# A change to a kernel

A Trainium2 kernel in raw Bass. Each change is traced through the code before it is run; then its result is given, and at the end why.

## The inputs

From the reference program:

~~~python
D_MODEL = 1024
BATCH = 1
SEQ = 512
DEPTH = 1
DEC_BATCH = 8
DEC_SEQ = 8
PAST_LEN = 4096
PAGE_SIZE = 128
MIX_WIDTH = D_MODEL
SB_HEAD_DIM = 64
SB_WIDTH = MIX_WIDTH // 2
SB_HEADS = SB_WIDTH // SB_HEAD_DIM
SB_SCALE = SB_HEAD_DIM ** -0.5
SB_BIAS_INIT = -7.0
CONV_CH = MIX_WIDTH - SB_WIDTH
CONV_GROUP_DIM = 64
CONV_GROUPS = CONV_CH // CONV_GROUP_DIM
CONV_K = 3
IN_WIDTH = 3 * SB_WIDTH + 3 * CONV_CH
N_MEM = 256
CA_HEADS = 4
CA_HEAD_DIM = 128
CA_WIDTH = CA_HEADS * CA_HEAD_DIM
CA_SCALE = CA_HEAD_DIM ** -0.5
D_FF = ((8 * D_MODEL // 3 + 255) // 256) * 256
BLOCK_Q = 128
EPS = 1e-6
kernel_name = "hymba_stickbreak_shortconv_decode_step"
~~~

The reference program's inputs, by name, type and shape:

~~~text
x_prompt: float32 [1, 512, 1024]
x_sample: float32 [8, 8, 1024]
mem_prompt: float32 [1, 256, 1024]
cache_sb_k: float32 [1, 320, 128, 8, 64]
cache_sb_v: float32 [1, 320, 128, 8, 64]
cache_mem_k: float32 [1, 8, 256, 4, 128]
cache_mem_v: float32 [1, 8, 256, 4, 128]
state_conv: float32 [1, 8, 2, 512]
page_table: int32 [8, 32]
g_mix: float32 [1, 1024]
w_in: float32 [1, 1024, 3072]
sb_bias: float32 [1, 8]
w_conv: float32 [1, 3, 512]
g_attn_out: float32 [1, 512]
g_conv_out: float32 [1, 512]
w_out: float32 [1, 1024, 1024]
g_mem: float32 [1, 1024]
g_ca: float32 [1, 1024]
w_cq: float32 [1, 1024, 512]
w_ck: float32 [1, 1024, 512]
w_cv: float32 [1, 1024, 512]
w_co: float32 [1, 512, 1024]
g_ffn: float32 [1, 1024]
w_gate: float32 [1, 1024, 2816]
w_up: float32 [1, 1024, 2816]
w_down: float32 [1, 2816, 1024]
g_final: float32 [1024]
~~~

## The kernel

This version passes the check below. Parts that the changes do not touch are left out, as marked.

~~~python
from contextlib import ExitStack
import numpy as np
import concourse.bass as bass
from concourse import mybir
F32 = mybir.dt.float32
F32R = mybir.dt.float32r
I32 = mybir.dt.int32
ALU = mybir.AluOpType
ACT = mybir.ActivationFunctionType
AX = mybir.AxisListType
P = 128
D = 1024
KD = D // P
SEQ = 512
NB = SEQ // P
BS, TS = 8, 8
NS = BS * TS
T = SEQ + NS
HALF = T // 2
HEADS, HD = 8, 64
HP = HEADS * HD // P
CH = 512
# ... lines 23 to 37 left out
G_MIX, G_MEM, G_CA, G_FFN, G_FIN, G_ATT, G_CONV, W_CONV, NVEC = 0, 8, 16, 24, 32, 40, 44, 48, 60
C_ID, C_SMASK, C_CMASK, C_SEL, NCONST = 0, 128, 384, 512, 640
def hybrid_layer(nc, x_p, x_s, mem, ck, cv, cmk, cmv, st_conv, ptab, g_mix, w_in, sb_bias, w_conv,
# ... lines 41 to 44 left out
    with ctx:
# ... lines 46 to 56 left out
        def sem(name):
            return ctx.enter_context(nc.semaphore(name))
        R_X, R_H, R_P = region(KD * T * 4), region(2 * KD * T * 4), region(24 * T * 4)
        R_W, R_M, R_K = region(6 * 8192), region(16384), region(8192)
        R_V, R_C, R_R = region(14336), region(4096), region(2304 + 1024 + 1024 + 320)
        xT = at("xT", [KD, T], R_X)
        h_hi = at("h_hi", [KD, T], R_H, F32R)
        h_lo = at("h_lo", [KD, T], R_H + KD * T * 4, F32R)
        pT = at("pT", [24, T], R_P)
# ... lines 66 to 68 left out
        rstd = at("rstd", [T], R_R)
# ... lines 70 to 72 left out
        x_sq = at("x_sq", [D], R_P + 38912)
        x_dg = at("x_dg", [5, P], R_P + 43008)
        x_tok = at("x_tok", [5, D], R_P + 18432)
        WS_PLACE = ((0, 1, R_H + 18432), (1, 3, R_H + 24576), (3, 5, R_W + 16384), (5, 8, R_P))
        w_s = [at(f"w_s{a}", [b - a, 3 * CH], off) for a, b, off in WS_PLACE]
        xg_s = at("xg_s", [KD, NS], R_P + 20 * T * 4)
        q_rows = at("q_rows", [CH], R_P + 21 * T * 4)
        ks_rows = at("ks_rows", [CH], R_P + 22 * T * 4)
# ... lines 81 to 89 left out
        v_tok = at("v_tok", [5, CH], R_V)
        k_rows = at("k_rows", [NB, CH], R_H + 24576)
        T_Q, T_K, T_A, T_B, T_C, T_U = 0, 4, 8, 12, 16, 20
# ... lines 93 to 146 left out
        ident = cc[:, C_ID:C_ID + P]
        cvec = at("cvec", [NVEC], R_C + 2560)
        ones = at("ones", [P], R_C + 2816)
        cst = at("cst", [8], R_C + 3328)
        bias_p = at("bias_p", [2, HEADS], R_C + 3360)
        bias_s = at("bias_s", [2], R_C + 3424)
        bias_col = at("bias_col", [1], R_C + 3456)
        bias_dg = at("bias_dg", [HEADS], R_C + 3488)
# ... lines 155 to 157 left out
        x_ss = at("x_ss", [8], R_C + 4032)
        y_r = at("y_r", [5], R_C + 4064)
        ps = ctx.enter_context(nc.psum_tensor("ps", [P, 8, 512], F32))
        def halves(ap):
            return ap.rearrange("p (a b) -> p a b", a=2)
        def tiled(ap, f=P):
            return ap.rearrange("p (a f) -> p a f", f=f)
        def kview(w):
            return w[0].rearrange("(k p) n -> p k n", p=P)
        views = {"inb": kview(w_in)[:, :, T_B * P:], "in": kview(w_in), "ck": kview(w_ck), "cv": kview(w_cv), "out": kview(w_out),
                 "cq": kview(w_cq), "co": kview(w_co), "gate": kview(w_gate), "up": kview(w_up),
                 "down": kview(w_down)}
        STAGES = [("inb", 8, 3), ("in", 8, 3), ("ck", 8, 1), ("cv", 8, 1), ("out", 8, 2), ("cq", 8, 1), ("co", 4, 2),
                  ("gu0", 8, 6), ("down0", 6, 4), ("gu1", 8, 5), ("down1", 5, 4)]
        FF0 = (0, 12)
        NAMES = [name for name, _, _ in STAGES]
        KN = {name: kn for name, kn, _ in STAGES}
        PAIRS = {name: pairs for name, _, pairs in STAGES}
        SLOT0 = {name: sum(2 * p for _, _, p in STAGES[:i]) for i, name in enumerate(NAMES)}
        WS0 = {name: SLOT0[name] - SLOT0["out"] for name in NAMES}
# ... lines 178 to 185 stand in the diff
        s_whi, s_wlo = sem("weights_hi"), sem("weights_lo")
        s_half_hi, s_half_lo = sem("half_slot_hi"), sem("half_slot_lo")
        s_wsl = [sem(f"sample_weights{i}") for i in range(4)]
        s_qkv, s_rs, s_qrows = sem("sample_qkv"), sem("sample_rstd"), sem("sample_q_k_v")
        s_mrow = sem("memory_rows_loaded")
        s_ghi, s_glo, s_gt, s_gf = sem("tile_hi"), sem("tile_lo"), sem("tile_summed"), sem("tile_evacuated")
        s_it, s_ic = sem("rows_transposed"), sem("rows_copied")
        s_csq = sem("conv_squares")
        GEMMS = [n for n in NAMES if n not in FRONT]
        s_tile = {n: sem(f"tile_{n}") for n in GEMMS}
        s_free = {n: sem(f"banks_{n}") for n in GEMMS}
        s_op = {n: sem(f"operand_{n}") for n in ("inb", "ck", "out", "cq", "co", "gu0")}
        s_hi = {n: sem(f"operand_hi_{n}") for n in ("inb", "ck", "out", "cq", "co", "gu0")}
        NORMS = ["inb", "ck", "att", "conv", "cq", "gu0", "fin"]
        s_acc = {n: sem(f"square_added_{n}") for n in ("out", "co", "down1")}
        s_sq = {n: sem(f"squares_{n}") for n in ("inb", "ck", "conv", "att")}
        s_sum = {n: sem(f"sums_{n}") for n in NORMS}
        s_ms = {n: sem(f"meansq_{n}") for n in NORMS}
        s_rt = {n: sem(f"root_{n}") for n in NORMS}
        s_evac = {n: sem(f"evacuated_{n}") for n in ("cq",)}
        s_dve = sem("vector_step")
        s_out, s_kv_out = sem("outputs_stored"), sem("kv_rows_stored")
        s_sig = sem("sigmoid_done")
        s_h, s_hid = sem("hidden_step"), sem("hidden_ready")
        s_y, s_sq_early, s_mix = sem("y_rstd"), sem("early_squares"), sem("mixer_scaled")
        p_ = {n: sem(f"prompt_{n}") for n in ("score", "om", "scan", "weight", "tr",
                                              "copied_a", "copied_d", "out", "out_copied")}
        m_ = {n: sem(f"sample_{n}") for n in ("queries", "k_copied_a", "k_copied_d", "score",
                                              "om", "run", "weight", "tr", "tr_copied", "pv",
                                              "rows", "rows_tr", "rows_copied")}
        s_kp = [sem(f"k_pages{i}") for i in range(4)]
        s_v1 = [sem(f"v_early_pages{i}") for i in range(V1 // 2)]
        s_v2 = [sem(f"v_late_pages{i}") for i in range(V2 // 2)]
        s_ktr, s_vsum = sem("k_page_transposed"), sem("v_page_summed")
        c_ = {n: sem(f"cross_{n}") for n in ("score", "max", "exp", "prob", "tr", "tr_copied", "out", "out_copied",
                                             "queries", "zeroed", "rows", "rows_tr")}
        s_cmk, s_cmv = sem("mem_k_loaded"), [sem("mem_v_loaded0"), sem("mem_v_loaded1")]
# ... lines 223 to 231 left out
        def batch(pairs_):
            a = len(units)
            units.extend(pairs_)
            return range(a, len(units))
        def rows_of(m):
            return P if m < NB else NS
        def to_tokens(src, k0, m, dst):
            r = rows_of(m)
            return [src[:, k0 + j, m * P:m * P + r] for j in range(4)], tiled(dst[0:r, :])
        U_XS = batch([([x_tok[0:NS, NB, (4 * kh + j) * P:(4 * kh + j + 1) * P] for j in range(4)],
                       xT[:, 4 * kh:4 * kh + 4, SEQ:T]) for kh in range(2)])
        U_VEC = batch([([vec_rows[0:NVEC, :]], cvec[:, :].rearrange("p (a f) -> p a f", a=1)),
# ... lines 244 to 251 stand in the diff
                mT[:, 4 * kh:4 * kh + 4, m * P:(m + 1) * P]) for m in range(MT) for kh in range(2)]
        I_MK = [([mkT[:, j, m * P:(m + 1) * P] for j in range(4)], tiled(mk_rows[:, m, :])) for m in range(MT)]
        I_MV = [([mvT[:, j, m * P:(m + 1) * P] for j in range(4)], tiled(mv_tok[:, m, :])) for m in range(MT)]
        I_CS = [([cs[:, j, :] for j in range(4)], cs_rows)]
        ITEMS = {LAST: I_V, LAST + 1: I_K[0:2], LAST + 2: I_K[2:4], LAST + 3: I_M[0:2], LAST + 4: I_M[2:4],
                 LAST + 11: I_MK, CHUNKS - 1: I_CS + I_MV}
        ITEM_BANK = {LAST: (3, 2, 5, 7)}
        FIRST_ITEM = {C: sum(len(v) for k, v in ITEMS.items() if k < C) for C in range(CHUNKS + 1)}
        SLOTS = [("inb", 4, "C", 0), ("inb", 8, "U", 0), ("in", 0, "Q", 0), ("inb", 0, "B", 0), ("in", 4, "K", 0),
                 ("inb", 4, "C", 2), ("inb", 8, "U", 2), ("in", 8, "V", 0), ("inb", 0, "B", 2), ("in", 0, "Q", 2),
# ... lines 262 to 276 left out
        U_SMK = [batch([([smk_tok[b][:, m, j * P:(j + 1) * P] for j in range(4)], smkT[:, b, :, m * P:(m + 1) * P])
# ... lines 278 to 280 left out
        def copied(eng, u):
            eng.wait_ge(s_ev[0], u // 2 + 1)
            eng.wait_ge(s_ev[1], (u + 1) // 2)
        def tr_pe(pe, us):
            for u in us:
                srcs, _ = units[u]
                if u >= 2:
                    pe.wait_ge(s_ev[u % 2], u // 2)
                for j, src in enumerate(srcs):
                    p_in, f = src.shape[0], src.shape[-1]
                    op = nc.tensor.transpose(ps[0:f, 4 + u % 2, j * P:j * P + p_in], src, ident[0:p_in, 0:p_in])
                op.then_inc(s_tr, 1)
        def tr_copy(eng, us, scale=None):
            for u in us:
                srcs, dst = units[u]
                p_in, f = srcs[0].shape[0], srcs[0].shape[-1]
                eng.wait_ge(s_tr, u + 1)
                bank = tiled(ps[0:f, 4 + u % 2, 0:len(srcs) * P])[:, :, 0:p_in]
                c = scale(u) if scale else None
                if eng is nc.vector:
                    op = nc.vector.tensor_copy(dst, bank) if c is None else \
                        nc.vector.tensor_scalar(dst, bank, c, None, ALU.mult)
                else:
                    op = nc.scalar.activation(dst, bank, ACT.Copy, scale=1.0 if c is None else c)
                op.then_inc(s_ev[u % 2], 1)
        def even(us):
            return [u for u in us if u % 2 == 0]
        def odd(us):
            return [u for u in us if u % 2]
        def rms_pe(pe, name, total, n, after=None, bank=6):
            if after:
                pe.wait_ge(s_rt[after], 1)
# ... lines 313 to 318 left out
        def rms_root(act, name, dst, n, feats, bank=6):
            nc.scalar.preload_act_table(ACT.Sqrt)
            act.wait_ge(s_ms[name], 1)
            nc.scalar.activation(halves(dst), ps[:, bank:bank + 2, 0:n // 2], ACT.Sqrt,
                                 bias=cst[:, 0:1], scale=1.0 / feats).then_inc(s_rt[name], 1)
        def rms_inv(dve, name, buf):
            dve.wait_ge(s_rt[name], 1)
            step(dve, nc.vector.reciprocal(buf, buf))
        def hi_parts(act, name, src, g0, tiles, dst0=0):
            for k in tiles:
                scale = 1.0 if g0 is None else cvec[:, g0 + k:g0 + k + 1]
                hi = m_hi if name == "ck" else c_hi if name == "out" and dst0 == 0 else h_hi
                nc.scalar.activation(hi[:, dst0 + k, :], src[:, k, :], ACT.Copy, scale=scale).then_inc(s_hi[name], 1)
# ... lines 332 to 343 left out
        def load_stage(sp, name, grants=()):
            n0, kn = WS0[name], KN[name]
            def body(i, free=True):
                for s in range(2):
                    if free:
                        sp.wait_ge(s_wlo, i * 2 + (n0 + s - 1))
                    if name[:2] == "gu":
                        src = views["gate" if s == 0 else "up"][:, :, bass.ds(i * SLOTW + FF0[int(name[2])] * P, SLOTW)]
                    elif name[:4] == "down":
                        k0 = FF0[int(name[4])] + s * kn
# ... lines 354 to 356 left out
                    sp.dma_start(w_raw[s][:, 0:kn, :], src).then_inc(s_full[s], 16)
# ... lines 358 to 361 left out
        def split_hi(act, name, i, s):
            act.wait_ge(s_full[s], i * 16 + (SLOT0[name] * 8 + 16))
            nc.scalar.activation(w_hi[s][:, 0:KN[name], :], w_raw[s][:, 0:KN[name], :], ACT.Copy).then_inc(s_whi, 1)
# ... lines 365 to 385 left out
        def split_hi_halves(act, name, first, second):
            act.wait_ge(s_full[0], SLOT0[name] * 8 + 16)
            nc.scalar.activation(w_hi[0][:, first, :], w_raw[0][:, first, :], ACT.Copy).then_inc(s_half_hi, 1)
            nc.scalar.activation(w_hi[0][:, second, :], w_raw[0][:, second, :], ACT.Copy).then_inc(s_whi, 1)
# ... lines 390 to 466 left out
        def gemm_out(pe):
# ... lines 468 to 494 left out
            pe.wait_ge(s_rt["att"], 1)
# ... lines 496 to 504 left out
        def k_pages(sp, C):
            for q in range(8):
                if C:
                    sp.wait_ge(s_ktr, 8 * C + q - 7)
# ... lines 509 to 530 left out
        def evac_residual(dve, name, total=None, square=None, scaled=None, next_lo=None):
# ... lines 532 to 535 left out
            def tile(i, j, last=False):
                dve.wait_ge(s_tile[name], i * 4 + (j + 3 if down else j + 1))
                x = tile_of(xT, i * n + j)
                if last and name == "co":
                    next_lo(range(2))
                if name == "out":
                    nc.vector.tensor_tensor(halves(square), pair(2 + j % 2), halves(rstd[:, :]), ALU.mult)\
                        .then_inc(s_mix, 1)
                    dve.wait_ge(s_mix, i * (2 * n) + (2 * j + 1))
                    nc.vector.tensor_tensor(x, x, halves(square), ALU.add).then_inc(s_mix, 1)
                    dve.wait_ge(s_mix, i * (2 * n) + (2 * j + 2))
                nc.vector.tensor_tensor(x, pair(j % 2), x, ALU.add).then_inc(s_free[name], 1)
                if total is not None:
                    if last:
                        next_lo(range(2 if name == "co" else KC, KD))
                    dve.wait_ge(s_free[name], i * n + (j + 3))
                    nc.vector.tensor_tensor(halves(square), x, x, ALU.mult).then_inc(s_acc[name], 1)
                    if scaled is not None:
                        nc.vector.tensor_scalar(tile_of(scaled, i * n + j), x,
                                                cvec[:, bass.ds(i * n + (G_FIN + j), 1)], None, ALU.mult)
                    dve.wait_ge(s_acc[name], i * (2 * n) + (2 * j + 1))
                    nc.vector.tensor_tensor(total[:, :], total[:, :], square[:, :], ALU.add).then_inc(s_acc[name], 1)
                    dve.wait_ge(s_acc[name], i * (2 * n) + (2 * j + 2))
# ... lines 559 to 571 left out
        def cross_exp(act, u):
            act.wait_ge(c_["max"], u + 1)
            for j in range(n_rows(u)):
                z = ps[:, 2 * (u % 2) + j // 2, (j % 2) * NMEM:(j % 2 + 1) * NMEM]
                op = nc.scalar.activation(prob[:, u % 2, j, :], z, ACT.Exp, scale=CA_SCALE,
                                          bias=sm[:, 4 + j:5 + j], accum_out=sm[:, 8 + j:9 + j])
            op.then_inc(c_["exp"], 1)
        def cross_act(act):
# ... lines 580 to 582 left out
            for u in range(UNITS):
# ... lines 584 to 605 left out
                else:
                    nc.scalar.activation(ca_rows[:, :], ps[:, 6 + u % 2, 0:P], ACT.Copy).then_inc(c_["rows"], 1)
# ... lines 608 to 610 left out
                nc.scalar.activation(dst, src, ACT.Copy).then_inc(c_["out_copied"], 1)
        def hidden_dve(dve, half):
# ... lines 613 to 615 left out
            with dve.Fori(0, PAIRS[name]) as i:
# ... lines 617 to 620 left out
                for t in range(2):
# ... lines 622 to 625 left out
                    nc.vector.tensor_tensor(gbuf[:, t, :], gbuf[:, t, :], sbuf_[:, t, :], ALU.mult).then_inc(s_h, 1)
                    dve.wait_ge(s_h, i * 8 + (h0 + 4 * t + 1))
                    nc.vector.tensor_tensor(ubuf[:, t, :], ubuf[:, t, :], gbuf[:, t, :], ALU.mult).then_inc(s_h, 1)
# ... lines 629 to 635 left out
        def cross_queries(dve, gg):
            for b in range(4):
                c0 = SEQ + 32 * gg + 8 * b
                op = nc.vector.tensor_copy(qc[:, b, :, 8 * b:8 * b + 8], caq[:, :, c0:c0 + 8])
            op.then_inc(c_["queries"], 1)
        def cross_max(dve, u):
# ... lines 642 to 648 left out
            nc.vector.tensor_scalar(sm[:, 4:4 + n], sm[:, 0:n], -CA_SCALE, None, ALU.mult).then_inc(c_["max"], 1)
# ... lines 650 to 688 left out
        def cross_pe(pe):
# ... lines 690 to 694 left out
            for u in range(UNITS):
                pe.wait_ge(c_["prob"], u + 1)
                for m in range(MT):
                    for j in range(n_rows(u)):
                        op = nc.tensor.transpose(ps[:, 2 * (u % 2) + m, j * P:(j + 1) * P],
                                                 prob[:, u % 2, j, m * P:(m + 1) * P], ident)
                op.then_inc(c_["tr"], 1)
                if u + 1 < 4:
                    tr_pe(pe, U_SMK[u + 1])
# ... lines 704 to 720 left out
                if u >= CAH:
                    pe.wait_ge(c_["rows"], u - CAH + 1)
                    nc.tensor.transpose(ps[:, 6 + u % 2, P:2 * P], ca_rows[:, :], ident).then_inc(c_["rows_tr"], 1)
                if u + 2 < UNITS:
                    cross_scores(pe, u + 2)
        block = ctx.enter_context(nc.Block())
# ... lines 727 to 733 stand in the diff
            sample_weights(0)
            sample_weights(1)
            sp.dma_start(ptb[0:1, :], ptab.rearrange("(o b) n -> o (b n)", o=1)).then_inc(s_pt, 16)
            sample_weights(2)
            sp.dma_start(cc[:, P:NCONST], shape_consts[:, P:NCONST]).then_inc(s_masks, 16)
            for i in range(2):
                sp.dma_start(x_tok[:, 2 * i:2 * i + 2, :],
                             x_p[0, 2 * i * P:(2 * i + 2) * P].rearrange("(m p) n -> p m n", p=P)).then_inc(s_x[i], 16)
            sample_weights(3)
            sp.wait_ge(s_pt, 16)
            def load_tiles(s):
                if s >= 2:
                    sp.wait_ge(s_gt, 2 * s - 2)
                sp.dma_start(mw_raw[s % 2][:, :, :], slot_source(s)).then_inc(s_full[s % 2], 16)
            load_tiles(0)
            sp.dma_start(m_tok[:, :, :], mem[0].rearrange("(m p) n -> p m n", p=P)).then_inc(s_m, 16)
            load_tiles(1)
            sp.wait_ge(s_pt, 16)
            k_pages(sp, 0)
            for C in range(1, CHUNKS):
                k_pages(sp, C)
# ... lines 755 to 758 left out
                if C == LAST + 2:
                    sp.wait_ge(s_vsum, 8 * LAST)
                    sp.dma_start(m_row[:, :, :], mem[0].rearrange("(m p) n -> p m n", p=P)).then_inc(s_mrow, 16)
                if C in (21, 23):
                    load_tiles(14 + (C - 21) // 2)
            sp.wait_ge(s_gt, TILES + 8)
# ... lines 765 to 767 left out
            sp.wait_ge(s_op["out"], KD)
# ... lines 769 to 771 left out
            sp.wait_ge(s_tile["out"], 4 * PAIRS["out"])
            for b in range(2):
                load_mem(cmv, b, smv_tok[b]).then_inc(s_cmv[0], 16)
            for b in range(2, BS):
                sp.wait_ge(s_tr, U_SMK[(b - 2) // 2][-1] + 1)
# ... lines 777 to 779 left out
            sp.wait_ge(s_kv_out, 16 * 4)
            sp.wait_ge(s_out, 16 * 9)
        @block.gpsimd
        def _(pool):
# ... lines 784 to 792 left out
            pool.wait_ge(s_ev[0], U_X[-1] // 2 + 1)
            pool.wait_ge(s_ev[1], (U_X[-1] + 1) // 2)
            pool.wait_ge(s_sq["inb"], 5)
# ... lines 796 to 812 left out
        @block.scalar
        def _(act):
            for k0, v, n in ((G_MIX, g_mix, 8), (G_MEM, g_mem, 8), (G_CA, g_ca, 8), (G_FFN, g_ffn, 8),
                             (G_ATT, g_att, 4), (G_CONV, g_conv, 4)):
                act.dma_start(vec_rows[k0:k0 + n, :], v[0].rearrange("(k p) -> k p", p=P)).then_inc(s_const, 16)
# ... lines 818 to 840 stand in the diff
                tr_copy(act, even(U_X[2 * m:2 * m + 2]))
            act.wait_ge(s_bmm, 1)
            nc.scalar.activation(bias_p[:, 0, :], ps[:, 6, 0:HEADS], ACT.Copy).then_inc(s_bc, 1)
            nc.scalar.activation(bias_p[:, 1, :], ps[:, 6, 0:HEADS], ACT.Copy, scale=-1.0).then_inc(s_bc, 1)
            nc.scalar.activation(bias_s[:, 0:1], ps[:, 7, 0:1], ACT.Copy).then_inc(s_bc, 1)
            nc.scalar.activation(bias_s[:, 1:2], ps[:, 7, 0:1], ACT.Copy, scale=-1.0).then_inc(s_bc, 1)
            def tile_hi(j):
                if j >= 2:
                    act.wait_ge(s_gt, j - 1)
                s, t = divmod(j, 2)
                act.wait_ge(s_full[s % 2], 16 * (s // 2 + 1))
                nc.scalar.activation(mw_hi[j % 2][:, :, :], mw_raw[s % 2][:, :, t * P:(t + 1) * P], ACT.Copy)\
                    .then_inc(s_ghi, 1)
            def copy_items(C):
                for i, (srcs, dst) in enumerate(ITEMS.get(C, [])):
# ... lines 856 to 860 left out
                    bank = ITEM_BANK.get(C, (3, 2, 1))[i]
                    nc.scalar.activation(dst, tiled(ps[0:f, bank, :]), ACT.Copy).then_inc(s_ic, 1)
            def copy_k(C):
                for q in range(0, 8, 2):
# ... lines 865 to 867 left out
                    nc.scalar.activation(kT[:, q // 4, :, (q % 4) * P:(q % 4 + 1) * P], tiled(ps[:, q % 3, :]),
                                         ACT.Copy).then_inc(m_["k_copied_a"], 1)
            def sample_sigmoids(S, w):
                act.wait_ge(m_["score"], S + 1)
                act.wait_ge(m_["weight"], S)
                nc.scalar.activation(beta_s[:, 0:w], ps[:, 3, 0:w], ACT.Sigmoid, scale=SB_SCALE,
                                     bias=bias_s[:, 0:1])
                nc.scalar.activation(om_s[:, 0:w], ps[:, 3, 0:w], ACT.Sigmoid, scale=-SB_SCALE,
                                     bias=bias_s[:, 1:2]).then_inc(m_["om"], 1)
            def copy_weights(S, new):
                act.wait_ge(m_["tr"], S + 1)
                if new:
                    nc.scalar.activation(awT_s[S > LAST + 1][:, 0, :], ps[:, 4, 0:P], ACT.Copy).then_inc(m_["tr_copied"], 1)
                else:
                    if S == LAST + 2:
                        act.wait_ge(s_gf, TILES)
                    nc.scalar.activation(awT_s[S > LAST + 1][:, :, :], tiled(ps[:, 4, :]), ACT.Copy).then_inc(m_["tr_copied"], 1)
            def prompt_sigmoids(u):
# ... lines 886 to 888 left out
                for h2 in range(2):
# ... lines 890 to 892 left out
                    nc.scalar.activation(beta[:, h2, 0:nk], z, ACT.Sigmoid, scale=SB_SCALE,
                                         bias=bias_p[:, 0, 2 * g + h2:2 * g + h2 + 1])
                    nc.scalar.activation(om[:, h2, 0:nk], z, ACT.Sigmoid, scale=-SB_SCALE,
                                         bias=bias_p[:, 1, 2 * g + h2:2 * g + h2 + 1]).then_inc(p_["om"], 1)
            def copy_prompt_weights(u):
# ... lines 898 to 901 left out
                nc.scalar.activation(awT[:, 0, 0:nk, :], tiled(ps[:, 5, 0:nk * P]), ACT.Copy).then_inc(p_["copied_a"], 1)
# ... lines 903 to 907 left out
            def conv_squares():
                act.wait_ge(s_csq, 1)
                nc.scalar.activation(c_sq[:, :, :], pT[:, T_C:T_C + KC, :], ACT.Square).then_inc(s_sq["conv"], 1)
# ... lines 911 to 913 left out
            def store_k_v():
                act.wait_ge(s_ic, FIRST_ITEM[LAST + 3])
                act.dma_start(out_v_p[0, 0].rearrange("(m p) h d -> p m (h d)", p=P), v_tok[:, 0:NB, :]).then_inc(s_kv_out, 16)
# ... lines 917 to 925 left out
            def group(g, last):
                for c in range(8):
# ... lines 928 to 942 left out
                    if 2 * C + 4 < TILES:
                        tile_hi(2 * C + 4)
                    if C + 1 < CHUNKS and mem_tile_chunk(C + 1):
                        tile_hi(mem_tile_chunk(C + 1))
                    if c < 7:
                        sample_sigmoids(9 * g + c + 2, SEQ)
                    elif not last:
                        sample_sigmoids(9 * g + 9, NS)
# ... lines 951 to 956 left out
                    if C == LAST + 5:
                        act.wait_ge(s_kv_out, 16 * 4)
                        hi_parts(act, "ck", mT, G_MEM, range(KD))
# ... lines 960 to 965 left out
                else:
                    store_memory_v()
                    hi_parts(act, "out", pT[:, T_C:T_C + KC, :], None, range(KC))
                    split_hi_halves(act, "out", HIGH, LOW)
# ... lines 970 to 988 stand in the diff
                act.dma_start(dst[0].rearrange("b t h d -> (b t) (h d)"), src).then_inc(s_kv_out, 16)
            act.wait_ge(s_m, 16)
            for m in range(MT):
                act.wait_ge(s_sq["ck"] if m else s_sq["inb"], m or 5)
# ... lines 993 to 998 stand in the diff
            nc.scalar.preload_act_table(ACT.Sigmoid)
            act.wait_ge(s_bc, 4)
# ... lines 1001 to 1007 stand in the diff
            hi_parts(act, "out", pT[:, T_A:T_A + KC, :], G_ATT, range(KC), KC)
            nc.scalar.activation(sq_a[:, 3, 0:SEQ], pT[:, T_A + 3, 0:SEQ], ACT.Square)
            nc.scalar.activation(sq_a[:, :, SEQ:T], pT[:, T_A:T_A + KC, SEQ:T], ACT.Square).then_inc(s_sq["att"], 1)
            split_hi(act, "out", 0, 1)
            rms_root(act, "att", rstd[:, :], T, CH)
            split_stage(act, "out", first=False)
            def operand(name, g0, prev, first=0):
                def run_():
                    act.wait_ge(s_tile[prev], 4 * PAIRS[prev])
                    for k in range(first, KD):
                        act.wait_ge(s_free[prev], k + 3)
                        hi_parts(act, name, xT, g0, [k])
                return run_
            for k in range(KC):
                act.wait_ge(s_free["out"], k + 3)
                hi_parts(act, "cq", xT, G_CA, [k])
            split_stage(act, "cq", between=operand("cq", G_CA, "out", KC),
                        after=lambda: rms_root(act, "cq", rstd[:, :], T, D))
            cross_act(act)
            def operand_co():
                hi_parts(act, "co", caoT, None, range(CAH))
# ... lines 1029 to 1037 left out
            def after_gu0():
                rms_root(act, "gu0", rstd[:, :], T, D)
# ... lines 1040 to 1044 left out
            nc.scalar.preload_act_table(ACT.Sqrt)
            act.wait_ge(s_ms["fin"], 1)
            nc.scalar.activation(y_r[:, :], ps[:, 6, 0:5], ACT.Sqrt, bias=cst[:, 0:1], scale=1.0 / D)\
                .then_inc(s_rt["fin"], 1)
            act.wait_ge(s_y, 1)
            for m in range(5):
                tr_copy(act, even(U_Y[2 * m:2 * m + 2]), lambda u: y_r[0:rows_of((u - U_Y[0]) // 2), (u - U_Y[0]) // 2:(u - U_Y[0]) // 2 + 1])
                copied(act, U_Y[2 * m + 1])
                if m < NB:
                    act.dma_start(y_p[0, m * P:(m + 1) * P, :], y_rows[:, m, :]).then_inc(s_out, 16)
            act.dma_start(y_s.rearrange("b t n -> (b t) n"), y_rows[0:NS, NB, :]).then_inc(s_out, 16)
        @block.vector
        def _(dve):
            nc.vector.memset(ones[:, :], 1.0).then_inc(s_set, 1)
            nc.vector.memset(cst[:, :], EPS).then_inc(s_set, 1)
            dve.wait_ge(s_id, 16)
            tr_copy(dve, odd(U_XS))
            nc.vector.memset(zeros[:, :], 0.0)
            nc.vector.memset(v_tok[NS:P, NB, :], 0.0)
# ... lines 1064 to 1073 stand in the diff
                u, y = pT[:, T_U + k % 2, :], pT[:, T_C + k, :]
                us, ys = (a[:, SEQ:T].rearrange("p (b t) -> p b t", t=TS) for a in (u, y))
                st = stT[:, k, :].rearrange("p (b j) -> p b j", j=2)
                def add(dst, src, wj):
                    step(dve, nc.vector.scalar_tensor_tensor(out=dst, in0=src, scalar=wj, in1=dst,
                                                             op0=ALU.mult, op1=ALU.add))
                step(dve, nc.vector.tensor_tensor(u, y, u, ALU.mult))
                step(dve, nc.vector.tensor_scalar(y, u, w[2], None, ALU.mult))
# ... lines 1082 to 1089 left out
            def gate(k):
                y = pT[:, T_C + k, :]
                op = nc.vector.tensor_tensor(y, y, pT[:, T_U + 2 + k % 2, :], ALU.mult)
# ... lines 1093 to 1121 left out
            def weights(S, R, w):
                dve.wait_ge(m_["om"], S + 1)
                if w == NS:
                    nc.vector.memset(run_s[:, w:w + 1], 1.0).then_inc(m_["run"], 1)
                    dve.wait_ge(m_["run"], R + 1)
                    R = R + 1
                nc.vector.tensor_tensor_scan(run_s[:, 0:w][:, ::-1], om_s[:, 0:w][:, ::-1], om_s[:, 0:w][:, ::-1],
                                             run_s[:, w:w + 1], ALU.mult, ALU.bypass).then_inc(m_["run"], 1)
                dve.wait_ge(m_["run"], R + 1)
                if w == NS:
                    if S:
                        dve.wait_ge(m_["tr"], S)
                    step(dve, nc.vector.memset(beta_s[:, NS:P], 0.0))
                nc.vector.tensor_tensor(beta_s[:, 0:w], beta_s[:, 0:w], run_s[:, 1:w + 1], ALU.mult)\
                    .then_inc(m_["weight"], 1)
                dve.wait_ge(m_["weight"], S + 1)
                nc.vector.tensor_copy(run_s[:, SEQ:SEQ + 1], run_s[:, 0:1]).then_inc(m_["run"], 1)
                dve.wait_ge(m_["run"], R + 2)
# ... lines 1140 to 1151 left out
            def copy_prompt_weights(u):
# ... lines 1153 to 1155 left out
                nk = u % NB + 1
                nc.vector.tensor_copy(awT[:, 1, 0:nk, :], tiled(ps[:, 7, 0:nk * P])).then_inc(p_["copied_d"], 1)
            def queries(G):
                for s in range(2):
                    for h2 in range(2):
                        op = nc.vector.tensor_copy(
                            q_bd[64 * h2:64 * h2 + 64, s, :, 16 * s + 8 * h2:16 * s + 8 * h2 + 8],
                            pT[64 * h2:64 * h2 + 64, T_Q:T_Q + HP, SEQ + 16 * G + 8 * s:SEQ + 16 * G + 8 * s + 8])
# ... lines 1164 to 1169 left out
            def conv_norm():
                rms_inv(dve, "conv", rstd_c[:, :])
                for k in range(KC):
                    y = pT[:, T_C + k, :]
                    step(dve, nc.vector.scalar_tensor_tensor(out=y, in0=y, scalar=cvec[:, G_CONV + k:G_CONV + k + 1],
                                                             in1=rstd_c[:, :], op0=ALU.mult, op1=ALU.mult))
                step(dve, nc.vector.memset(run[:, :, P:SEQ + 1:P], 1.0))
            def group(g, last):
                for c in range(8):
                    C, u = 8 * g + c, 8 * g + c - LAST
                    if 2 * C + 1 < TILES:
# ... lines 1181 to 1186 stand in the diff
                        evac(2 * C + 2)
                    if mem_tile_chunk(C):
                        evac(mem_tile_chunk(C))
                    if C in (1, 2):
                        convolve(C - 1)
# ... lines 1192 to 1206 left out
                    if c < 7:
                        weights(9 * g + c + 2, 19 * g + 5 + 2 * c, SEQ)
                    if C == LAST + 5:
                        lo_parts(dve, "ck", mT, G_MEM, range(KD))
                if not last:
                    weights(9 * g + 9, 19 * g + 19, NS)
                else:
                    lo_parts(dve, "out", pT[:, T_C:T_C + KC, :], None, range(KC))
                dve.wait_ge(m_["pv"], g + 1)
                nc.vector.tensor_copy(o_pair[:, :, :], tiled(ps[:, 6, 0:2 * P])).then_inc(m_["rows"], 1)
                dve.wait_ge(m_["rows_tr"], g + 1)
                for s in range(2):
                    for h2 in range(2):
                        rows = tiled(ps[64 * h2:64 * h2 + 64, 6, s * P:(s + 1) * P], 32)
                        op = nc.vector.tensor_copy(
                            pT[64 * h2:64 * h2 + 64, T_A:T_A + HP, SEQ + 16 * g + 8 * s:SEQ + 16 * g + 8 * s + 8],
                            rows[:, :, 16 * s + 8 * h2:16 * s + 8 * h2 + 8])
                op.then_inc(m_["rows_copied"], 1)
                if not last:
                    weights(9 * g + 10, 19 * g + 22, SEQ)
            tr_copy(dve, odd(U_X))
            for m in range(5):
                dve.wait_ge(s_sq["inb"], 5)
                op = nc.vector.tensor_scalar(x_dg[0:rows_of(m), m, :], ident[0:rows_of(m), :],
                                             x_ss[0:rows_of(m), m:m + 1], None, ALU.mult)
            op.then_inc(s_sum["inb"], 1)
            dve.wait_ge(s_qkv_a, 1)
# ... lines 1234 to 1244 stand in the diff
                dve.wait_ge(s_sq["ck"], m + 1)
                op = nc.vector.tensor_scalar(m_dg[:, m, :], ident, x_ss[:, 5 + m:6 + m], None, ALU.mult)
            op.then_inc(s_sum["ck"], 1)
            evac(0)
# ... lines 1249 to 1255 stand in the diff
            dve.wait_ge(s_sq_early, 1)
            for k in (1, 2):
                step(dve, nc.vector.tensor_tensor(sq_a[:, 0, 0:SEQ], sq_a[:, 0, 0:SEQ], sq_a[:, k, 0:SEQ], ALU.add))
            dve.wait_ge(p_["out_copied"], 4 * GROUPS)
            lo_parts(dve, "out", pT[:, T_A:T_A + KC, :], G_ATT, range(KC), KC, KC)
# ... lines 1261 to 1265 left out
            rms_inv(dve, "att", rstd[:, :])
            def operand_lo(name, g0):
                return lambda tiles: lo_parts(dve, name, xT, g0, tiles, 0, tiles[0])
# ... lines 1269 to 1271 left out
            rms_inv(dve, "cq", rstd[:, :])
            dve.wait_ge(s_out, 16 * 4)
            evac_scaled(dve, "cq", caq, rstd[:, :])
# ... lines 1275 to 1283 left out
            rms_inv(dve, "gu0", rstd[:, :])
            for half in range(2):
                hidden_dve(dve, half)
                name = f"down{half}"
                grant(s_free[name], 2)
                if half == 0:
# ... lines 1290 to 1294 left out
            dve.wait_ge(s_rt["fin"], 1)
            step(dve, nc.vector.reciprocal(y_r[:, :], y_r[:, :]))
            grant(s_y, 1)
            for m in range(5):
                tr_copy(dve, odd(U_Y[2 * m:2 * m + 2]), lambda u: y_r[0:rows_of((u - U_Y[0]) // 2), (u - U_Y[0]) // 2:(u - U_Y[0]) // 2 + 1])
# ... lines 1300 to 1320 stand in the diff
                                     start=True, stop=True).then_inc(s_bmm, 1)
                    for m in range(NB):
                        pe.wait_ge(s_x[m // 2], 16)
                        tr_pe(pe, U_X[2 * m:2 * m + 2])
            op.then_inc(s_qkv, 1)
            def x_rms():
                pe.wait_ge(s_sum["inb"], 1)
                pe.wait_ge(s_bc, 4)
# ... lines 1329 to 1335 stand in the diff
                pe.wait_ge(s_rt["inb"], 1)
                for m in range(MT):
                    op = nc.tensor.matmul(ps[:, 6, m * P:(m + 1) * P], ones[:, :], m_dg[:, m, :], start=True, stop=True)
                op.then_inc(s_ms["ck"], 1)
            def tile(j):
# ... lines 1341 to 1348 stand in the diff
                    pe.wait_ge(s_gf, j)
                if kind in "CUB":
                    hi, lo, parts = h_hi, h_lo, [(5, 0, HALF), (7, HALF, T)]
                elif kind in "QKV":
                    hi, lo, parts = h_hi, h_lo, [(5 + 2 * (j % 2), 0, SEQ)]
                else:
                    hi, lo, parts = m_hi, m_lo, [(3, 0, NMEM)]
                t = slice(j % 2 * P, j % 2 * P + P)
                for k in range(KD):
                    if j == 0:
                        pe.wait_ge(s_op["inb"], k + 1)
                    for w, (weights, x) in enumerate(((mw_hi[j % 2][:, k, :], hi), (mw_hi[j % 2][:, k, :], lo),
                                                      (mw_lo[j // 2 % 2][:, k, t], hi))):
                        for bank, a, b in parts:
                            op = nc.tensor.matmul(ps[:, bank, 0:b - a], weights, x[:, k, a:b],
                                                  start=k == 0 and w == 0, stop=k == KD - 1 and w == 2)
                op.then_inc(s_gt, 1)
            def items(C):
                for i, (srcs, _) in enumerate(ITEMS.get(C, [])):
                    bank = ITEM_BANK.get(C, (3, 2, 1))[i]
# ... lines 1369 to 1492 left out
            def group(g, last):
                for c in range(8):
# ... lines 1495 to 1513 left out
                    if C == LAST - 1:
                        pe.wait_ge(s_rt["conv"], 1)
# ... lines 1516 to 1527 left out
                for s in range(2):
                    op = nc.tensor.transpose(ps[:, 6, s * P:(s + 1) * P], o_pair[:, s, :], ident)
                op.then_inc(m_["rows_tr"], 1)
                if not last:
                    weight_transposes(9 * g + 9, 1, u - 1)
# ... lines 1533 to 1543 stand in the diff
            weight_transposes(0, 1, 0)
            scores(0)
            pe.wait_ge(s_rt["ck"], 1)
            new_sums(0)
            for g in range(GROUPS):
# ... lines 1549 to 1559 left out
            for m in range(5):
                op = nc.tensor.matmul(ps[0:rows_of(m), 6, m:m + 1], gbuf[:, 0, m * P:m * P + rows_of(m)],
                                      ones[:, 0:1], start=True, stop=True)
            op.then_inc(s_ms["fin"], 1)
            tr_pe(pe, U_Y)
# ... lines 1565 to 1599 left out
~~~

## The check

Each version is built for the chip and then run in the instruction-level simulator with its race detector on. The run must end, and the outputs must be finite and agree with the reference within bounds. A version can fail by a data race, a semaphore race, a deadlock, NaN or inf, wrong values, a read of memory that it has not written, or a refusal by the build. The simulator fills memory that was never written with NaN and refuses most reads of bytes that still belong to an earlier tile.

## Change 1, to the kernel above

~~~diff
--- before.py
+++ after.py
@@ -178,8 +178,9 @@
         FRONT = ("inb", "in", "ck", "cv")
         s_id, s_x = sem("identity_loaded"), [sem(f"x_loaded{i}") for i in range(3)]
         s_const, s_m, s_pt = sem("consts_loaded"), sem("mem_loaded"), sem("ptab_loaded")
-        s_set, s_masks = sem("ones_and_token_set"), sem("masks_loaded")
+        s_set, s_masks = sem("ones_and_token_set"), sem("masks_and_bias_loaded")
         s_qkv_a, s_vrow = sem("sample_qkv_first_rows"), sem("sample_v_row")
+        s_qk = sem("sample_q_k_transposed_then_copied")
         s_tr, s_ev = sem("unit_transposed"), [sem("bank4_copied"), sem("bank5_copied")]
         s_bmm, s_bc = sem("bias_product"), sem("bias_copied")
         s_full = [sem("weights_loaded0"), sem("weights_loaded1")]
@@ -244,8 +245,6 @@
                        ([st_rows[0:2 * BS, j * P:(j + 1) * P] for j in range(4)], stT[:, :, :])])
         U_X = batch([([x_tok[:, m, (4 * kh + j) * P:(4 * kh + j + 1) * P] for j in range(4)],
                       xT[:, 4 * kh:4 * kh + 4, m * P:(m + 1) * P]) for m in range(NB) for kh in range(2)])
-        U_QK = batch([([r[0:NS, j * P:(j + 1) * P] for j in range(4)], pT[:, t:t + 4, SEQ:T])
-                      for r, t in ((q_rows, T_Q), (ks_rows, T_K))])
         I_V = [([vT[:, j, m * P:(m + 1) * P] for m in range(NB)], v_tok[:, 0:NB, j * P:(j + 1) * P]) for j in range(HP)]
         I_K = [([pT[:, T_K + j, m * P:(m + 1) * P] for m in range(NB)], k_rows[:, :, j * P:(j + 1) * P]) for j in range(HP)]
         I_M = [([m_row[:, m, (4 * kh + j) * P:(4 * kh + j + 1) * P] for j in range(4)],
@@ -727,7 +726,8 @@
         @block.sync
         def _(sp):
             sp.dma_start(cc[:, 0:P], shape_consts[:, 0:P]).then_inc(s_id, 16)
-            sp.dma_start(x_tok[0:NS, NB, :], x_s.rearrange("b t n -> (b t) n")).then_inc(s_x[2], 16)
+            for half in range(2):
+                sp.dma_start(x_tok[half * NS:(half + 1) * NS, NB, :], x_s.rearrange("b t n -> (b t) n")).then_inc(s_x[2], 16)
             def sample_weights(i):
                 k0, k1, _ = WS_PLACE[i]
                 sp.dma_start(w_s[i][:, :, :], views["in"][:, k0:k1, 0:3 * CH]).then_inc(s_wsl[i], 16)
@@ -818,23 +818,22 @@
             act.dma_start(vec_rows[G_FIN:G_FIN + 8, :], g_fin.rearrange("(k p) -> k p", p=P)).then_inc(s_const, 16)
             act.dma_start(vec_rows[W_CONV:NVEC, :], w_conv[0].rearrange("j (k p) -> (j k) p", p=P)).then_inc(s_const, 16)
             act.dma_start(st_rows[0:2 * BS, :], st_conv[0].rearrange("b k n -> (b k) n")).then_inc(s_const, 16)
-            act.dma_start(bias_col[0:HEADS, :], sb_bias[0].rearrange("(h o) -> h o", o=1)).then_inc(s_const, 16)
+            act.dma_start(bias_col[0:HEADS, :], sb_bias[0].rearrange("(h o) -> h o", o=1)).then_inc(s_masks, 16)
             act.wait_ge(s_set, 2)
             def square(m):
-                r = rows_of(m)
                 if m < NB:
                     act.wait_ge(s_x[m // 2], 16)
                     act.wait_ge(s_sq["inb"], m + 1)
                 else:
-                    act.wait_ge(s_x[2], 16)
-                nc.scalar.activation(x_sq[0:r, :], x_tok[0:r, m, :], ACT.Square, accum_out=x_ss[0:r, m:m + 1])\
+                    act.wait_ge(s_x[2], 32)
+                nc.scalar.activation(x_sq[:, :], x_tok[:, m, :], ACT.Square, accum_out=x_ss[:, m:m + 1])\
                     .then_inc(s_sq["inb"], 1)
             tr_copy(act, even(U_XS))
             tr_copy(act, U_VEC)
             square(NB)
             nc.scalar.preload_act_table(ACT.Sqrt)
             act.wait_ge(s_sq["inb"], 1)
-            nc.scalar.activation(x_ss[0:NS, 7:8], x_ss[0:NS, NB:NB + 1], ACT.Sqrt, bias=cst[0:NS, 0:1], scale=1.0 / D)\
+            nc.scalar.activation(x_ss[:, 7:8], x_ss[:, NB:NB + 1], ACT.Sqrt, bias=cst[:, 0:1], scale=1.0 / D)\
                 .then_inc(s_rs, 1)
             for m in range(NB):
                 square(m)
@@ -970,19 +969,20 @@
                     nc.scalar.activation(sq_a[:, 0:3, 0:SEQ], pT[:, T_A:T_A + 3, 0:SEQ], ACT.Square)\
                         .then_inc(s_sq_early, 1)
             copied(act, U_X[-1])
-            hi_parts(act, "inb", xT, G_MIX, range(4))
             tile_hi(0)
-            hi_parts(act, "inb", xT, G_MIX, range(4, KD))
+            hi_parts(act, "inb", xT, G_MIX, range(KD))
             act.wait_ge(s_ms["inb"], 1)
             nc.scalar.activation(rstd[:, 0:SEQ], ps[:, 6, 0:SEQ], ACT.Sqrt, bias=cst[:, 0:1], scale=1.0 / D)
-            nc.scalar.activation(rstd[:, SEQ:T], ps[:, 7, 0:NS], ACT.Sqrt, bias=cst[:, 0:1], scale=1.0 / D)\
+            nc.scalar.activation(rstd[:, SEQ:T], ps[:, 3, 0:NS], ACT.Sqrt, bias=cst[:, 0:1], scale=1.0 / D)\
                 .then_inc(s_rt["inb"], 1)
             act.wait_ge(s_rs, 2)
             act.wait_ge(s_qkv, 1)
             copied(act, U_VEC[-1])
-            nc.scalar.activation(v_tok[0:NS, NB, :], ps[0:NS, 2, :], ACT.Copy, scale=x_ss[0:NS, 7:8]).then_inc(s_vrow, 1)
-            tr_copy(act, even(U_QK))
+            two = ps[:, 0:2, :].rearrange("p b n -> p (b n)")
+            nc.scalar.activation(v_tok[0:NS, NB, :], two[NS:P, 256:768], ACT.Copy, scale=x_ss[NS:P, 7:8]).then_inc(s_vrow, 1)
             tile_hi(1)
+            act.wait_ge(s_qk, 2)
+            nc.scalar.activation(pT[:, T_K:T_K + 4, SEQ:T], tiled(ps[:, 4, 256:512], NS), ACT.Copy).then_inc(s_qk, 1)
             act.wait_ge(s_vrow, 1)
             act.wait_ge(s_qrows, 1)
             for src, dst in ((v_tok[0:NS, NB, :], out_v_s), (ks_rows[0:NS, :], out_k_s)):
@@ -993,6 +993,7 @@
                 nc.scalar.activation(x_sq[:, :], m_tok[:, m, :], ACT.Square,
                                      accum_out=x_ss[:, 5 + m:6 + m]).then_inc(s_sq["ck"], 1)
             copy_k(0)
+            tile_hi(2)
             act.wait_ge(s_ms["ck"], 1)
             nc.scalar.activation(rstd_m[:, :], ps[:, 6, 0:NMEM], ACT.Sqrt, bias=cst[:, 0:1], scale=1.0 / D)\
                 .then_inc(s_rt["ck"], 1)
@@ -1001,7 +1002,6 @@
             sample_sigmoids(0, NS)
             copy_weights(0, True)
             sample_sigmoids(1, SEQ)
-            tile_hi(2)
             for g in range(GROUPS):
                 group(g, g == GROUPS - 1)
             act.wait_ge(m_["rows_copied"], GROUPS)
@@ -1064,10 +1064,11 @@
             copied(dve, U_VEC[-1])
             gain = cvec[:, G_MIX:G_MIX + KD].rearrange("p (k o) -> p k o", o=1).to_broadcast([P, KD, NS])
             nc.vector.tensor_tensor(xg_s[:, :, :], xT[:, :, SEQ:T], gain, ALU.mult).then_inc(s_set, 1)
+            dve.wait_ge(s_masks, 32)
             nc.vector.tensor_scalar(bias_dg[0:HEADS, :], ident[0:HEADS, 0:HEADS], bias_col[0:HEADS, 0:1], None,
                                     ALU.mult).then_inc(s_set, 1)
             dve.wait_ge(s_rs, 1)
-            nc.vector.reciprocal(x_ss[0:NS, 7:8], x_ss[0:NS, 7:8]).then_inc(s_rs, 1)
+            nc.vector.reciprocal(x_ss[:, 7:8], x_ss[:, 7:8]).then_inc(s_rs, 1)
             step(dve, nc.vector.memset(q_bd[:, :, :, :], 0.0))
             def convolve(k):
                 w = [cvec[:, W_CONV + 4 * j + k:W_CONV + 4 * j + k + 1] for j in range(3)]
@@ -1181,6 +1182,8 @@
                         evac(2 * C + 1)
                     if C + 1 < CHUNKS:
                         copy_k(C + 1)
+                    if C == 0:
+                        weights(1, 3, SEQ)
                     if c == 7 and not last:
                         queries(g + 1)
                     if 2 * C + 2 < TILES:
@@ -1234,11 +1237,13 @@
             lo_parts(dve, "inb", xT, G_MIX, range(4))
             dve.wait_ge(s_rs, 2)
             dve.wait_ge(s_qkv, 1)
-            nc.vector.tensor_scalar(ks_rows[0:NS, :], ps[0:NS, 1, :], x_ss[0:NS, 7:8], None, ALU.mult)
+            nc.vector.tensor_scalar(ks_rows[0:NS, 0:256], ps[0:NS, 1, 0:256], x_ss[0:NS, 7:8], None, ALU.mult)
+            nc.vector.tensor_scalar(ks_rows[0:NS, 256:512], ps[NS:P, 0, 0:256], x_ss[NS:P, 7:8], None, ALU.mult)
             nc.vector.tensor_scalar(q_rows[0:NS, :], ps[0:NS, 0, :], x_ss[0:NS, 7:8], None, ALU.mult).then_inc(s_qrows, 1)
             lo_parts(dve, "inb", xT, G_MIX, range(4, KD), 0, 4)
-            tr_copy(dve, odd(U_QK))
-            copied(dve, U_QK[-1])
+            dve.wait_ge(s_qk, 1)
+            nc.vector.tensor_copy(pT[:, T_Q:T_Q + 4, SEQ:T], tiled(ps[:, 4, 0:256], NS)).then_inc(s_qk, 1)
+            dve.wait_ge(s_qk, 2)
             queries(0)
             rms_inv(dve, "inb", rstd[:, :])
             for m in range(MT):
@@ -1249,7 +1254,6 @@
             copy_k(0)
             weights(0, 0, NS)
             rms_inv(dve, "ck", rstd_m[:, :])
-            weights(1, 3, SEQ)
             for g in range(GROUPS):
                 group(g, g == GROUPS - 1)
             grant(s_free["out"], 2)
@@ -1300,21 +1304,23 @@
         @block.tensor
         def _(pe):
             pe.wait_ge(s_id, 16)
-            pe.wait_ge(s_x[2], 16)
+            pe.wait_ge(s_x[2], 32)
             tr_pe(pe, U_XS)
-            pe.wait_ge(s_const, 16 * 10)
+            pe.wait_ge(s_const, 16 * 9)
             tr_pe(pe, U_VEC)
             pe.wait_ge(s_set, 3)
             for i, (k0, k1, _) in enumerate(WS_PLACE):
                 pe.wait_ge(s_wsl[i], 16)
                 for k in range(k0, k1):
-                    for n in range(3):
-                        op = nc.tensor.matmul(ps[0:NS, n, :], xg_s[:, k, :], w_s[i][:, k - k0, n * CH:(n + 1) * CH],
-                                              start=k == 0, stop=k == KD - 1)
+                    for bank, a, b in ((0, 0, 512), (1, 512, 768)):
+                        for half in range(2):
+                            c0 = 768 * half
+                            op = nc.tensor.matmul(ps[NS * half:NS * (half + 1), bank, 0:b - a], xg_s[:, k, :],
+                                                  w_s[i][:, k - k0, c0 + a:c0 + b], start=k == 0, stop=k == KD - 1)
                 if i == 1:
                     op.then_inc(s_qkv_a, 1)
                 if i == 2:
-                    pe.wait_ge(s_masks, 16)
+                    pe.wait_ge(s_masks, 32)
                     pe.wait_ge(s_set, 4)
                     nc.tensor.matmul(ps[:, 6, 0:HEADS], ones[0:HEADS, :], bias_dg[0:HEADS, :], start=True, stop=True)
                     nc.tensor.matmul(ps[:, 7, 0:1], cc[0:HEADS, C_SEL:C_SEL + P], bias_col[0:HEADS, :],
@@ -1329,7 +1335,7 @@
                 for m in range(5):
                     r = rows_of(m)
                     c = (m % 4) * P
-                    op = nc.tensor.matmul(ps[:, 6 + m // 4, c:c + r], ones[0:r, :], x_dg[0:r, m, 0:r], start=True, stop=True)
+                    op = nc.tensor.matmul(ps[:, 3 if m == NB else 6, c:c + r], ones[0:r, :], x_dg[0:r, m, 0:r], start=True, stop=True)
                 op.then_inc(s_ms["inb"], 1)
             def memory_rms():
                 pe.wait_ge(s_sum["ck"], 1)
@@ -1341,8 +1347,7 @@
                 kind, _ = tile_out(j)
                 pe.wait_ge(s_glo, j + 1)
                 if j == 0:
-                    pe.wait_ge(s_rt["inb"], 1)
-                    copied(pe, U_QK[-1])
+                    copied(pe, U_X[-1])
                 if j == TILES:
                     pe.wait_ge(s_op["ck"], KD)
                 if j and j != TILES:
@@ -1533,11 +1538,17 @@
                     scores(8 * g + 8)
                     new_sums(g + 1)
             x_rms()
+            tile(0)
             pe.wait_ge(s_qrows, 1)
-            tr_pe(pe, U_QK)
-            tile(0)
+            for r, c in ((q_rows, 0), (ks_rows, 256)):
+                for j in range(4):
+                    op = nc.tensor.transpose(ps[:, 4, c + j * NS:c + (j + 1) * NS], r[0:NS, j * P:(j + 1) * P],
+                                             ident[0:NS, 0:NS])
+            op.then_inc(s_qk, 1)
             pe.wait_ge(s_vrow, 1)
             k_transposes(0)
+            pe.wait_ge(s_rt["inb"], 1)
+            pe.wait_ge(s_qk, 3)
             new_scores(0)
             memory_rms()
             tile(1)
~~~

### Trace

1. Hunks in order.
- Semaphores: `s_masks` renamed, `s_qk` added.
- `U_QK` removed; later unit numbers drop by 2, an even shift.
- `x_s` loaded twice into `x_tok[:, NB]`, partitions 0:64 and 64:128; `s_x[2]` reaches 32.
- `bias_col` DMA moves from `s_const` to `s_masks`; `square` and the sqrt of `x_ss` cover 128 partitions.
- ScalarE: `tile_hi(0)` goes first; sample rstd read from bank 3; `v_tok` read from `two[NS:P, 256:768]`; K copy from bank 4 columns 256:512 after `s_qk >= 2`.
- `tile_hi(2)` moves earlier.
- VectorE: wait `s_masks >= 32`; reciprocal on 128 partitions; `weights(1, 3, SEQ)` moves into `group` at C == 0; `ks_rows` built in two halves; Q copy from bank 4 columns 0:256.
- TensorE: waits 32, `16 * 9`, 32; QKV matmuls packed into banks 0 and 1 by partition half; `x_rms` writes bank 3 for m == NB; `tile(0)` drops `s_rt["inb"]` and waits `copied(pe, U_X[-1])`; `tile(0)` precedes eight transposes into bank 4; new waits `s_rt["inb"]` and `s_qk >= 3` before `new_scores(0)`.

2. DMA counts. `s_const` now gets six loop DMAs plus `g_fin`, `w_conv`, `st_rows`: 9 x 16 = 144, equal to `16 * 9`. `s_masks` gets the `cc` load and `bias_col`: 32, and both printed waits ask for 32. `s_x[2]` gets two loads and both printed waits ask for 32. Every wait is at the full total, so partial counts cannot satisfy one. The GpSimd block is partly left out.

3. QKV layout. Half 0 (partitions 0:64): bank 0 holds columns 0:512 (Q), bank 1 columns 0:256 hold 512:768 (K first half). Half 1 (partitions 64:128): bank 0 holds 768:1280, that is K second half in 0:256 and V 0:256 in 256:512; bank 1 holds 1280:1536, V 256:512. `ps[NS:P, 0, 0:256]` is K's second half. `two[NS:P, 256:768]` is bank 0 columns 256:512 then bank 1 columns 0:256: V in order. The two groups of each bank sit in quadrants 0-1 and 2-3; the Trainium skill, "PSUM — Partial Sum Buffer", states that `first_mm` clears only the quadrants written, so `start=k == 0` of half 1 leaves half 0 intact. `x_ss[NS:P, 7:8]` is written by the widened sqrt and reciprocal from the duplicated rows, and read after `s_rs >= 2`. The values map correctly.

4. Bank 0 readers. Do two engines now read one bank x quadrant at once? VectorE runs `tensor_scalar(ks_rows[0:NS, 256:512], ps[NS:P, 0, 0:256], ...)` after `s_qkv_a >= 1`, `lo_parts(range(4))`, `s_rs >= 2`, `s_qkv >= 1`. ScalarE runs `activation(v_tok[0:NS, NB, :], two[NS:P, 256:768], ...)` after `s_ms["inb"] >= 1`, `s_rs >= 2`, `s_qkv >= 1`. Both touch bank 0, partitions 64:128. Before the change ScalarE read bank 2 and VectorE banks 0 and 1, so no pair existed.
 - ScalarE after VectorE? Its last waits before the copy are `copied(act, U_X[-1])`, `tile_hi(0)`'s `s_full`, `s_ms["inb"]`, `s_rs`, `s_qkv`, `copied(act, U_VEC[-1])`. `s_ms["inb"]` comes from `x_rms`, which waits `s_sum["inb"]` and `s_bc`; VectorE raises `s_sum["inb"]` before the `ks_rows` lines. `act.wait_ge(s_qrows, 1)` stands after the `v_tok` copy. No edge.
 - VectorE after ScalarE? `lo_parts(range(4))` (body left out) can depend at most on ScalarE work tied to `hi_parts`, which precedes the copy. `s_vrow` is waited by TensorE and ScalarE, not by VectorE ahead of these lines. No edge.
 The same PSUM page states that ScalarE-read with VectorE-read on one bank x quadrant raises `PSUM_COLLISION`, even on disjoint columns. The pair is unordered: a bank conflict. Bank 1 is clean: VectorE reads partitions 0:64, ScalarE 64:128.

5. Bank 4 and `s_qk`. TensorE raises it to 1 on the last transpose; VectorE waits 1, copies columns 0:256, raises 2; ScalarE waits 2, copies 256:512, raises 3; TensorE waits 3. The chain is serial, so the two bank 4 readers are ordered. Transposes follow `copied(pe, U_X[-1])` inside `tile(0)`, so earlier bank 4 copies are done.

6. `dve.wait_ge(s_qk, 2)` then `queries(0)`. VectorE's own increment makes 2; ScalarE's makes 3 only after 2. `queries` reads only `T_Q`, which VectorE wrote itself. The value 2 is always reached by VectorE's increment, so this wait is sound. K in `pT` is read by `new_scores(0)` behind `s_qk >= 3`.

7. `tile(0)` without `s_rt["inb"]`. It writes banks 5 and 7. The rstd reads are now banks 6 and 3. Bank 7's earlier reader, the `bias_s` copies, is covered by `s_bc >= 4` in `x_rms`; bank 5 by `copied(pe, U_X[-1])`. Banks 3 and 6 are rewritten only after the new `s_rt["inb"]` wait before `new_scores(0)`. `k_transposes(0)` into banks 0 to 2 follows `s_qrows` and `s_vrow`. These close.

8. Deadlock check. `tile(0)` needs `s_glo >= 1` (its producer is left out) and `s_op["inb"]` up to 8, which VectorE's second `lo_parts` gives before it waits `s_qk >= 1`. ScalarE's `hi_parts(range(KD))` precedes its `s_qk` wait. `tile_hi(2)` waits `s_gt >= 1`, raised by `tile(0)` early. `weights(1, 3, SEQ)` at C == 0 waits `m_["om"] >= 2` from `sample_sigmoids(1, SEQ)`, outside the ScalarE group; the run counter sequence 0, 3, 5 is kept since `weights(2, 5, ...)` follows later in the same trip. The TensorE group is left out. No cycle shows in the printed lines.

9. Legality. `tensor_scalar` with PSUM input and pointer scalar at partition 64 writes partitions 0:64; the ScalarE copy does the same and reads across two banks, 512 elements. Matmul outputs start at partition 0 or 64 with at most 512 columns. The Trainium skill does not say whether the partition shift from 64 to 0 is refused; this stays a smaller risk.

10. Weighing. Counts, layout and the `s_qk` chain hold. The fault found is step 4: unordered VectorE and ScalarE reads of bank 0, quadrants 2 and 3, with no semaphore path in either direction, present on every schedule as a missing order. A build refusal of the partition shift is possible but unsupported by any cited rule. The forecast is a PSUM bank conflict reported as a data race.

Verdict before the run: it fails with a data race (chance of passing: 30 in 100).

### Result

The version failed with a data race.

~~~text
PsumBankConflict: PSUM bank conflict (core 0): Activation READ(ps) and the earlier DVE READ(ps) both use PSUM bank 0, partitions 64-95, and nothing orders them: the earlier instruction is DVE instruction #24 and engine Activation is only synchronized with DVE instructions through #18.
Prior Instruction I-9554 : DVE TensorScalarPtr out=[dt.float32@ks_rows_72_set+256:[[512, 64], [1, 256]]] in=[dt.float32@ps_set+262144:[[4096, 64], [1, 256]], dt.float32@x_ss_161_set+519:[[8, 64], [1, 1]]] op0=AluOpType.mult reverse0=False op1=AluOpType.bypass reverse1=False apply_transpose=False is_tensor_scalar_addr=False is_scalar_tensor_tensor=False is_tensor_tensor_scan=False negate_second_output=False 
Current Instruction I-8298 : ACT Activation wait:S[bank5_copied]>=2 out=[dt.float32@v_tok_82_set+2048:[[2560, 64], [1, 512]]] in=[dt.float32@ps_set+262400:[[4096, 64], [1, 512]], 0, dt.float32@x_ss_161_set+519:[[8, 64], [1, 1]], 0] func=ActivationFunctionType.Copy  update:S[sample_v_row]++1
~~~

## Trying a fix

Step 4 found this fault: the message's DVE #24 is the `ks_rows[0:NS, 256:512]` read, and Activation, synchronized only through #18, is the `v_tok` copy. A repair must order them; moving the existing `s_qrows` wait ahead of that copy suffices, without another semaphore.

~~~diff
--- before.py
+++ after.py
@@ -979,4 +979,5 @@
             act.wait_ge(s_qkv, 1)
             copied(act, U_VEC[-1])
+            act.wait_ge(s_qrows, 1)
             two = ps[:, 0:2, :].rearrange("p b n -> p (b n)")
             nc.scalar.activation(v_tok[0:NS, NB, :], two[NS:P, 256:768], ACT.Copy, scale=x_ss[NS:P, 7:8]).then_inc(s_vrow, 1)
@@ -985,5 +986,4 @@
             nc.scalar.activation(pT[:, T_K:T_K + 4, SEQ:T], tiled(ps[:, 4, 256:512], NS), ACT.Copy).then_inc(s_qk, 1)
             act.wait_ge(s_vrow, 1)
-            act.wait_ge(s_qrows, 1)
             for src, dst in ((v_tok[0:NS, NB, :], out_v_s), (ks_rows[0:NS, :], out_k_s)):
                 act.dma_start(dst[0].rearrange("b t h d -> (b t) (h d)"), src).then_inc(s_kv_out, 16)
~~~

`s_qrows` rises on VectorE's third read, behind both `ks_rows` reads, so the copy follows them all. VectorE reaches that increment without `s_vrow`, and the `hi_parts` that its `lo_parts` likely needs stand earlier on ScalarE, so no cycle shows. The stores stay behind the moved wait. The moved `weights(1, 3, SEQ)` and the left-out group lines could still hide a second fault; passing is likelier. Chance of passing: 77 in 100.

The patched version passed the check.

The run confirms that the moved `s_qrows` wait orders the two reads of bank 0 and that no second fault shows in the simulator; the patched version was not run on a chip. It cures the fault. The copy can no longer overlap the three row reads, although ordering it after the second `ks_rows` read would do. Ordering is not the only repair, as the try has it: reads placed in separate banks or quadrants need no order. The try's remark that no cycle shows rests on the left-out body of `lo_parts`; the patched run ended, so no deadlock arose there.

## Why change 1 failed

The rule that decides the case comes from the Trainium skill, "PSUM — Partial Sum Buffer": two engines may not access one bank x quadrant at once, reads on disjoint columns included. In the original kernel ScalarE read bank 2 and VectorE banks 0 and 1, so the lines needed no order. On a chip an overlap would raise `PSUM_COLLISION` and mostly return wrong data, by that page (not run).

The trace in hindsight. Step 4 decided it. Its claim about `lo_parts(range(4))` rested on a left-out body; step 2 (GpSimd block), steps 6 and 7 (`new_scores`, `k_transposes`) and step 8 (`s_glo` producer, TensorE group) also rested on left-out lines. The doubt of step 9 is settled for the build: the failing version built and ran to the conflict, and the patched version keeps both reads of partitions 64:128 into 0:64. The patched version also keeps the packed layout, the counts, the `s_qk` chain and the moved `weights` call, and it passed the check with them.

To carry over. When matmul outputs are repacked across PSUM banks and partition halves, list for each bank and 32-partition quadrant the engines that read or write it. Accesses of two engines to one bank x quadrant need an order between them, through one semaphore or a chain of them, or a separate bank or quadrant each, even for reads of disjoint columns.
